# A change to a kernel

A Trainium2 kernel in raw Bass. Each change is traced through the code before it is run; then its result is given, and at the end why.

## The inputs

From the reference program:

~~~python
D_MODEL = 2048
BATCH = 1
SEQ = 256
DEPTH = 1
GRID_W = 64
CTX_LEN = 256
N_MIXERS = 3
N_LAYERS_A = (DEPTH + 2) // N_MIXERS
N_LAYERS_B = (DEPTH + 1) // N_MIXERS
N_LAYERS_C = DEPTH // N_MIXERS
NORM_EPS = 1e-6
ROPE_THETA = 10000.0
SSM_D_INNER = 2 * D_MODEL
SSM_HEAD_DIM = 64
SSM_HEADS = SSM_D_INNER // SSM_HEAD_DIM
SSM_STATE = 128
SSM_GROUPS = 8
SSM_CONV = 3
SSM_CHUNK = 128
SSM_CONV_DIM = SSM_D_INNER + 2 * SSM_GROUPS * SSM_STATE
SSM_IN_DIM = SSM_D_INNER + SSM_CONV_DIM + 2 * SSM_HEADS
HEAD_DIM = 128
WIN_HEADS = D_MODEL // HEAD_DIM
WIN_KV_HEADS = 4
WINDOW = 128
BLOCK = 128
DIFF_HEADS = D_MODEL // (2 * HEAD_DIM)
MOE_GROUPS = 4
MOE_EXPERTS_PER_GROUP = 8
MOE_EXPERTS = MOE_GROUPS * MOE_EXPERTS_PER_GROUP
MOE_TOP_K = 2
MOE_D_FF = D_MODEL // 4
MOE_BLOCK = 128
F32 = jnp.float32
kernel_name = "hybrid_ssd_swa_diffattn_hmoe_dit"
~~~

The reference program's inputs, by name, type and shape:

~~~text
x: float32 [1, 256, 2048]
c: float32 [1, 2048]
ctx: float32 [1, 256, 2048]
c_ctx: float32 [2048]
ada_w: float32 [1, 2048, 12288]
ada_b: float32 [1, 12288]
norm_g: float32 [1, 2, 2048]
ssm_w_in: float32 [1, 2048, 10368]
ssm_conv_w: float32 [1, 3, 6144]
ssm_conv_b: float32 [1, 6144]
ssm_a_log: float32 [1, 2, 64]
ssm_dt_bias: float32 [1, 2, 64]
ssm_d: float32 [1, 64]
ssm_norm_g: float32 [1, 4096]
ssm_w_out: float32 [1, 4096, 2048]
win_w_qkv: float32 [0, 2048, 3072]
win_q_g: float32 [0, 128]
win_k_g: float32 [0, 128]
win_sinks: float32 [0, 16]
win_w_out: float32 [0, 2048, 2048]
diff_w_qkv: float32 [0, 2048, 6144]
diff_q_g: float32 [0, 128]
diff_k_g: float32 [0, 128]
diff_lam: float32 [0, 4, 128]
diff_subln_g: float32 [0, 256]
diff_w_out: float32 [0, 2048, 2048]
moe_w_group: float32 [1, 2048, 4]
moe_b_group: float32 [1, 4]
moe_w_expert: float32 [1, 2048, 32]
moe_b_expert: float32 [1, 32]
moe_w_gate: float32 [1, 32, 2048, 512]
moe_w_up: float32 [1, 32, 2048, 512]
moe_w_down: float32 [1, 32, 512, 2048]
~~~

## The kernel

This version passes the check below. Parts that the changes do not touch are left out, as marked.

~~~python
from contextlib import ExitStack
import numpy as np
import concourse.bass as bass
from concourse import mybir
F32 = mybir.dt.float32
F32R = mybir.dt.float32r
I32 = mybir.dt.int32
U32 = mybir.dt.uint32
ALU = mybir.AluOpType
ACT = mybir.ActivationFunctionType
AX_X = mybir.AxisListType.X
P = 128
EPS = 1e-6
NEG = -1.0e30
CHUNKS = [("B", 0), ("C", 0), ("x", 0), ("z", 0), ("z", 1), ("x", 1), ("z", 2), ("z", 3), ("x", 2), ("x", 3)]
# ... lines 16 to 20 left out
NADA = 8
ADA_STEP = {0: 0, 1: 1, 2: 2, 3: 3, 5: 4, 6: 5, 7: 6, 8: 7}
LOADS = [("w", 0)] + [t for n in range(NCH - 1) for t in [("w", n + 1)] + ([("a", ADA_STEP[n])] if n in ADA_STEP else [])]
RAW = 3
SLOTS = 64
def build(nc, t):
    D = t["x"].shape[2]
    L = t["x"].shape[1]
    LC = t["ctx"].shape[1]
    T = L + LC
    KC = D // P
    TT = L // P
    DI = t["ssm_norm_g"].shape[1]
    IC = DI // P
    HEADS = t["ssm_d"].shape[1]
    CD = t["ssm_conv_w"].shape[2]
    GN = (CD - DI) // 2
    GROUPS = GN // P
    R = HEADS // GROUPS
    GC = IC // GROUPS
# ... lines 41 to 45 left out
    ADA1 = 2 * KC
    ADA2 = 4 * KC
# ... lines 48 to 52 left out
    DT_POS = 4 * NB1 // 2
# ... lines 54 to 57 left out
    HALF = R // 2
# ... lines 59 to 61 left out
    WC = 3 * P
# ... lines 63 to 71 left out
    def w_in_at(g, n):
        kind, c = CHUNKS[n]
        return {"z": Z0 + 512 * g + P * c, "x": X0 + 512 * g + P * c, "B": B0 + P * g, "C": C0 + P * g}[kind]
    def conv_col(g, n):
        kind, c = CHUNKS[n]
        return {"x": GC * g + c, "B": IC + g, "C": IC + GROUPS + g}[kind]
    with ExitStack() as ctx:
        def sb(name, shape, dt=F32):
            return ctx.enter_context(nc.sbuf_tensor(name, shape, dt))
        def sem(name):
            return ctx.enter_context(nc.semaphore(name))
        ident = sb("ident", [P, P])
        ones = sb("ones", [P, P])
# ... lines 85 to 88 left out
        packs = sb("packs", [P, 3, P])
        adab = packs[:, 0, 0:96]
        g0col, g1col = packs[:, 1, 96:112], packs[:, 1, 112:128]
        ngcol = packs[:, 2, 96:128]
        tapc = sb("tapc", [P, 4, 48])
        cvec = sb("cvec", [P, KC, 2])
# ... lines 95 to 97 left out
        sel = sb("sel", [P, 2])
        arow = sb("arow", [P, 512])
# ... lines 100 to 113 left out
        def at(name, kb, shape, dt=F32):
            size = int(np.prod(shape[1:])) * 4
            assert kb * KB + size <= ARENA, name
            return nc.alloc_sbuf_tensor_at(name, shape, dt, offset=base + int(kb * KB))
        hTh = at("hTh", 0, [P, KC, T], F32R)
        hTl = at("hTl", 32, [P, KC, T], F32R)
        raw = at("raw", 64, [P, RAW, D])
        whi = at("whi", 88, [P, 2, D], F32R)
        wlo = at("wlo", 104, [P, 2, D], F32R)
        xtok = at("xtok", 120, [P, 4, 512])
        xdtf = at("xdtf", 128, [P, TT, 512])
        xwf = at("xwf", 132, [P, TT, 512])
        bc = at("bc", 136, [P, R, L])
        ce = at("ce", 144, [P, R, L])
        wts = at("wts", 152, [P, R, WC])
        zs = at("zs", 164, [P, GC, L])
        dx = at("dx", 168, [P, GC, L])
        st = at("st", 172, [P, 2, 512])
# ... lines 132 to 136 left out
        th = at("th", 184, [P, 2, T])
        slx = at("slx", 188, [P, 2, T])
        cbm = at("cbm", 192, [P, 2, WC])
        ybuf = at("ybuf", 195, [P, 2, L])
        xrows = at("xrows", 120, [P, 4, D])
        xnT = at("xnT", 152, [P, KC, T])
        prow = at("prow", 184, [P, 3, P])
        sqr0 = at("sqr0", 186, [P, D])
        dtw = at("dtw", 120, [P, 8, T])
        a1rows = at("a1rows", 186, [P, 2, 512])
        cpad = at("cpad", 194, [P, KC, 32])
        drow = at("drow", 196, [P, HEADS])
        yraw = at("yraw", 0, [P, IC, L])
        yh = at("yh", 32, [P, IC, L], F32R)
# ... lines 151 to 157 stand in the diff
        shift_b = at("shift_b", 180, [P, D])
        x1 = at("x1", 0, [P, TT, D])
        h2 = at("h2", 16, [P, TT, D])
# ... lines 161 to 177 left out
        wt = [at(f"wt{j}", kb, [P, D]) for j, kb in enumerate((88, 96, 104, 112, 152, 160, 168, 176, 120, 128, 136, 144))]
# ... lines 179 to 184 left out
        slot = at("slot", 193.5, [P, P])
        itab = at("itab", 188, [1, 3 * P], I32)
        hdn = at("hdn", 190, [P, FC, SLOTS])
        blkdiag = at("blkdiag", 191, [P, 2, P])
        gtanh = at("gtanh", 191, [P, FC, SLOTS])
        gsil = at("gsil", 192, [P, FC, SLOTS])
# ... lines 191 to 199 stand in the diff
        s_const = sem("s_const")
        s_raw = [sem(f"s_raw{i}") for i in range(RAW)]
        s_ptr = sem("s_ptr")
# ... lines 203 to 210 left out
        s_ada = [sem(f"s_adaq{i}") for i in range(4)]
        s_bT = sem("s_bT")
        s_h = sem("s_h")
        s_hh = sem("s_hh")
        s_hl = sem("s_hl")
# ... lines 216 to 221 stand in the diff
        s_th = sem("s_th")
        s_prod = sem("s_prod")
        s_T = sem("s_T")
# ... lines 225 to 243 left out
        s_ebc = sem("s_ebc")
        s_wts = sem("s_wts")
        s_ce = sem("s_ce")
# ... lines 247 to 265 stand in the diff
        s_yt = sem("s_yt")
        s_yh = sem("s_yh")
        s_yl = sem("s_yl")
        s_a2 = sem("s_a2")
# ... lines 270 to 318 left out
        def a_view(slot):
            return raw[:, slot, :].rearrange("p (k n) -> p k n", k=4)
        def w_view(ring, slot):
            return ring[:, slot, :].rearrange("p (k n) -> p k n", k=KC)
        def raw_of(pos):
            return pos % RAW
        def raw_count(idx3, pos):
            return 16 * (idx3 + pos // RAW + 1)
        POS = {x: i for i, x in enumerate(LOADS)}
        def group_raw(g):
            return PRE // RAW + (len(LOADS) // RAW) * g
        @block.sync
        def _(sp):
            def front_load(pos):
                if pos == DT_POS:
                    src = w_in[:, :, DT0:DT0 + P]
                    sp.dma_start(w_view(raw, pos % RAW), src).then_inc(s_raw[pos % RAW], 16)
                    return
                a = pos - (pos > DT_POS)
                sp.dma_start(a_view(pos % RAW), ada_tile(A1_ORDER[a // 4], a % 4)).then_inc(s_raw[pos % RAW], 16)
            def front_free(pos):
                if pos == DT_POS:
                    sp.wait_ge(s_lo, 1)
                    return
                for i in range(4):
                    sp.wait_ge(s_ada[i], pos - (pos > DT_POS) + 1)
            for pos in range(PRE):
                if pos == RAW:
                    sp.dma_start(xrows[:, 0:2, :], t["x"][0].rearrange("(t p) d -> p t d", p=P)).then_inc(s_x, 16)
                    sp.dma_start(xrows[:, 2:4, :], t["ctx"][0].rearrange("(t p) d -> p t d", p=P)).then_inc(s_x, 16)
                if pos >= RAW:
                    front_free(pos - RAW)
                front_load(pos)
            def slot_free(g, pos, first):
                if pos >= RAW:
                    (kind, n), bg = LOADS[pos - RAW], g
                elif not first:
                    (kind, n), bg = LOADS[pos - RAW + len(LOADS)], g - 1
                else:
                    front_free(PRE - RAW + pos)
                    return
# ... lines 360 to 366 stand in the diff
                    if kind == "w" and CHUNKS[n] == ("z", 0):
                        src = w_in[:, :, bass.ds(g * 256 + g * 256, P)]
                    elif kind == "w":
                        src = w_in[:, :, bass.ds(w_in_at(g, n), P)]
                    else:
                        src = ada_tile(2 * g + (NB1 + n // 4), n % 4)
                    sp.dma_start(a_view(raw_of(pos)) if kind == "a" else w_view(raw, raw_of(pos)), src).then_inc(s_raw[raw_of(pos)], 16)
            group_loads(0, first=True)
            with sp.Fori(1, GROUPS) as g:
                group_loads(g)
            def y_load(g):
                for i in range(2):
# ... lines 379 to 386 stand in the diff
            for k in range(IC):
                if k < RAW:
                    bk, bn = LOADS[len(LOADS) - RAW + k]
# ... lines 390 to 396 stand in the diff
                if k == 2:
                    y_load(GROUPS - 1)
                    sp.wait_ge(s_fin2, IC)
# ... lines 400 to 403 left out
            sp.wait_ge(s_yl, IC)
            sp.wait_ge(s_yss, IC)
# ... lines 406 to 413 left out
            sp.wait_ge(s_wo, IC)
# ... lines 415 to 439 left out
            for q in range(4 * TT):
                nb, tt = q % 4, q // 4
                sp.wait_ge(s_acc2, nblk * (4 * TT) + (4 + q + 1))
                sp.dma_start(t["out"][0, tt * P:(tt + 1) * P, nb * 512:nb * 512 + 512], x1[:, tt, nb * 512:nb * 512 + 512]).then_inc(s_out[q % 2], 16)
# ... lines 444 to 446 left out
        def _(pool):
            pool.memset(ident[:, :], 0.0).then_inc(s_const, 1)
            pool.memset(ones[:, :], 1.0).then_inc(s_const, 1)
# ... lines 450 to 460 left out
            for i in range(2):
                rows = slice(HEADS * i, HEADS * (i + 1))
                pool.dma_start(cum_d[rows, :], dtw[rows, 6, 0:L]).then_inc(s_yst[i], 16)
# ... lines 464 to 470 left out
            def group_io(s):
# ... lines 472 to 474 left out
                for c in range(GC):
                    pool.wait_ge(s_fin2, GC * s + c + 1)
                    pool.dma_start(y_d[bass.ds(512 * s + P * c, P), :], ybuf[:, c % 2, :]).then_inc(s_yst[c % 2], 16)
# ... lines 478 to 487 left out
            pool.wait_ge(s_fin2, IC)
            for i, dst in enumerate((gate_b, shift_b, scale_b)):
                pool.dma_start(dst[:, :], mod_d[KC * i:KC * i + KC, :].rearrange("a b -> (a b)").partition_broadcast(P)).then_inc(s_modb, 16)
            for k in range(IC):
                if k % GC == 0:
                    pool.wait_ge(s_yld[k // GC], 16)
# ... lines 494 to 500 left out
            pool.wait_ge(s_wo, IC)
# ... lines 502 to 509 left out
        def _(act):
            ab = t["ada_b"][0].rearrange("(a b) -> a b", b=P)
            cw = t["ssm_conv_w"][0].rearrange("s (a b) -> (s a) b", b=P)
            col = lambda v: v.rearrange("(a b) -> a b", b=P)
            act.dma_start(prow[96:112, 0, :], col(t["c"][0])).then_inc(s_pack, 16)
            act.dma_start(prow[112:128, 0, :], col(t["c_ctx"])).then_inc(s_pack, 16)
            act.dma_start(prow[0:96, 0, :], ab).then_inc(s_pack, 16)
            act.dma_start(prow[0:96, 1, :], cw[0:96, :]).then_inc(s_pack, 16)
            act.dma_start(prow[96:112, 1, :], col(t["norm_g"][0, 0])).then_inc(s_pack, 16)
            act.dma_start(prow[112:128, 1, :], col(t["norm_g"][0, 1])).then_inc(s_pack, 16)
            act.dma_start(prow[0:48, 2, :], cw[96:144, :]).then_inc(s_pack, 16)
            act.dma_start(prow[48:96, 2, :], col(t["ssm_conv_b"][0])).then_inc(s_pack, 16)
            act.dma_start(prow[96:128, 2, :], col(t["ssm_norm_g"][0])).then_inc(s_pack, 16)
# ... lines 523 to 526 left out
            act.activation(cth[:, :, :], cvec[:, :, :], ACT.Tanh).then_inc(s_cvec, 1)
# ... lines 528 to 536 left out
            for tt in range(4):
                act.activation(xrows[:, tt, :], xrows[:, tt, :], ACT.Copy, scale=rstd[:, tt:tt + 1]).then_inc(s_xn, 1)
            def round_rows(j):
                for k in range(4 * j, 4 * j + 4):
                    act.wait_ge(s_h, 2 * k + 2)
                    act.activation(hTh[:, k, :], xnT[:, k, :], ACT.Copy).then_inc(s_hh, 1)
            def conv_hi(g, n):
                m = NCH * g + (n + 1)
# ... lines 545 to 551 stand in the diff
            act.activation(whi[:, 0, :], raw[:, DT_POS % RAW, :], ACT.Copy).then_inc(s_hi, 1)
            for j in range(1, len(BLOCK_PAIRS)):
                round_rows(j)
            conv_hi(0, 0)
# ... lines 556 to 565 left out
            act.activation(dtw[:, 7, 0:LC], dtw[:, 6, L:T], ACT.Exp, scale=-1.0, bias=tot[:, 0:1]).then_inc(s_dw, 1)
            def tanh_of(g, n):
                w = T if CHUNKS[n][0] in "Bx" else L
                act.wait_ge(s_drain, NCH * g + (n + 1))
                act.activation(th[:, n % 2, 0:w], cv[:, n % 2, 0:w], ACT.Tanh).then_inc(s_th, 1)
            def turn_store(g, n):
                i = TURN_AT[n]
                act.wait_ge(s_T, NTURN * g + (i + 1))
                if n == 0:
                    act.activation(btok[:, :, :], TURN[:, 0:2 * P].rearrange("p (t n) -> p t n", t=2), ACT.Copy).then_inc(s_Tev, 1)
                else:
                    c = CHUNKS[n][1]
                    act.activation(xtok[:, :, P * c:P * c + P], TURN[:, :].rearrange("p (t n) -> p t n", t=4), ACT.Copy).then_inc(s_Tev, 1)
            def decays(s, hf):
                i = 2 * s + (hf + 1)
                act.wait_ge(s_seg, i)
# ... lines 582 to 588 stand in the diff
                for n in range(NCH):
                    if w and n in (4, 9):
                        ada_row(g, n // 9)
                    if w and n + 1 < NCH and not (isinstance(g, int) and g == 0 and n == 0):
                        conv_hi(g, n + 1)
                    if w and n + 1 == NCH:
                        if not (isinstance(g, int) and g == GROUPS - 1):
# ... lines 596 to 602 left out
                    if w and n in CONV_AT:
                        width = T if CHUNKS[n][0] in "Bx" else L
                        act.wait_ge(s_win, NCH * g + (n + 2))
# ... lines 606 to 609 left out
                        col = conv_col(g, n)
                        act.activation(cv[:, n % 2, 0:width], banks[(n + 1) % 2][:, 0:width], ACT.Identity,
                                       scale=tapc[:, 1, bass.ds(col, 1)], bias=tapc[:, 3, bass.ds(col, 1)]).then_inc(s_cvA, 1)
# ... lines 613 to 616 left out
                    if ssd and n == 2:
                        act.wait_ge(s_st, s + 1)
                        act.activation(st[:, 0, :], STK[0][:, :], ACT.Copy)
                        act.activation(st[:, 1, :], STK[1][:, :], ACT.Copy).then_inc(s_stev, 1)
# ... lines 621 to 630 stand in the diff
            steps(GROUPS - 1, True, True)
            steps(GROUPS, False, True)
            for k in range(IC):
                if k % GC == 0:
                    act.wait_ge(s_yld[k // GC], 16)
                act.activation(yh[:, k, :], yraw[:, k, :], ACT.Copy, scale=ngcol[:, k:k + 1]).then_inc(s_yh, 1)
                m = M_OUT + k
                act.wait_ge(s_raw[(OUT0 + k) % RAW], 16 * ((OUT0 + k) // RAW + 1))
                if k >= 2:
                    act.wait_ge(s_wo, k - 1)
                act.activation(whi[:, m % 2, :], raw[:, (OUT0 + k) % RAW, :], ACT.Copy).then_inc(s_hi, 1)
# ... lines 642 to 649 left out
            for k in range(1, KC, 2):
                act.wait_ge(s_h2t, k + 1)
                act.activation(h2T[:, k, :], banks[k % 2][:, 0:L], ACT.Copy).then_inc(s_h2tA, 1)
            for tt in range(TT):
                act.activation(h2h[:, tt, :], h2[:, tt, :], ACT.Copy).then_inc(s_h2h, 1)
# ... lines 655 to 661 left out
            for k in range(1, KC, 2):
                act.wait_ge(s_xg, k + 1)
                act.activation(xgT[:, k, 0:ROWS], banks[4 + k % 4][:, :], ACT.Copy).then_inc(s_xgA, 1)
            act.wait_ge(s_tab, 1)
            nblk = act.value_load(itab[0:1, 2 * P:2 * P + 1], min_val=2, max_val=P)
            def expert(b):
                for h in range(2):
                    act.wait_ge(s_gu[h], b * NQ + NQ)
                act.activation(gsb[:, :], banks[0][:, :], ACT.Copy).then_inc(s_gc, 1)
# ... lines 671 to 677 left out
        def _(dve):
            chained = [0]
            def ch(ins):
                chained[0] += 1
                ins.then_inc(s_v, 1)
                dve.wait_ge(s_v, chained[0])
# ... lines 684 to 692 left out
            dve.tensor_copy(cpad[:, :, 0:2], cvec[:, :, :]).then_inc(s_cvec, 1)
            dve.tensor_reduce(sel[:, :], ident[:, :].rearrange("p (i s) -> p s i", s=32)[:, 0:2, :], AX_X, ALU.add).then_inc(s_cvec, 1)
# ... lines 695 to 701 left out
            def ada_rows(n):
                blk = A1_ORDER[n]
                for i in range(4):
                    dve.wait_ge(s_ada[i], 4 * n + 4)
# ... lines 706 to 724 left out
            def rest(k):
                dve.wait_ge(s_hh, k + 1)
                dve.tensor_tensor(hTl[:, k, :], xnT[:, k, :], hTh[:, k, :].bitcast(F32), ALU.subtract).then_inc(s_hl, 1)
# ... lines 728 to 733 left out
            def lo(m, slot, raw_tile, free=True):
                dve.wait_ge(s_hi, m + 1)
                if free:
                    dve.wait_ge(s_win, m - 1)
                dve.tensor_tensor(wlo[:, slot, :], raw_tile, whi[:, slot, :].bitcast(F32), ALU.subtract).then_inc(s_lo, 1)
            def conv_lo(g, n):
                lo(NCH * g + (n + 1), (n + 1) % 2, raw[:, raw_of(POS[("w", n)]), :],
                   free=not (isinstance(g, int) and g == 0 and n == 0))
            ada_rows(2)
            ada_rows(3)
            lo(0, 0, raw[:, DT_POS % RAW, :], free=False)
            modulated(1)
            for j in range(2, len(BLOCK_PAIRS)):
# ... lines 747 to 752 stand in the diff
            dve.wait_ge(s_win, 1)
            dve.wait_ge(s_pack, 16 * SMALL)
            dve.tensor_scalar(dtw[:, X, :], banks[0][:, :], dtb[:, 0:1], None, ALU.add).then_inc(s_dtx, 1)
# ... lines 756 to 776 left out
            dve.tensor_tensor(dtw[:, WX, 0:LC], dtw[:, WX, 0:LC], dtw[:, SP_, L:T], ALU.mult).then_inc(s_dec, 1)
# ... lines 778 to 781 left out
            def store(g, n):
                kind, c = CHUNKS[n]
# ... lines 784 to 790 left out
                else:
                    i = NTURN * g + TURN_BEFORE[n]
                    if not (isinstance(g, int) and (g == 0 and TURN_BEFORE[n] <= 0)):
                        dve.wait_ge(s_T, i)
                    dst, w = slx[:, n % 2, :], T
                dve.scalar_tensor_tensor(dst, th[:, n % 2, 0:w], 1.0, cv[:, n % 2, 0:w], ALU.add, ALU.mult).then_inc(s_prod, 1)
                if kind == "B":
                    if not (isinstance(g, int) and g == 0):
# ... lines 799 to 801 left out
            def skip_term(g, n):
                c = CHUNKS[n][1]
                dve.wait_ge(s_prod, NCH * g + (n + 1))
                dve.tensor_scalar(dx[:, c, :], slx[:, n % 2, 0:L], dcol[:, bass.ds(GC * g + c, 1)], None, ALU.mult).then_inc(s_dx, 1)
            def differences(s, hf):
# ... lines 807 to 813 stand in the diff
                        j0, j1 = (tokg[:, 2 + j, d, HALF * hf + r:HALF * hf + r + 1] for j in range(2))
                        if d == 0:
                            a, b = (0, 2 * P, 0, L), (2 * P, WC, P, L)
                        else:
                            a, b = (0, P, 0, P), (P, WC, 0, L)
                        for (o0, o1, i0, i1), cj in ((a, j0), (b, j1)):
                            last = dve.tensor_scalar(wts[:, q, o0:o1], bc[:, q, i0:i1], cj, 0.0, ALU.subtract, ALU.min)
                last.then_inc(s_seg, 1)
            def weights(s, hf):
# ... lines 823 to 825 left out
                for d in range(2):
                    w = wts[:, d * HALF:(d + 1) * HALF, :]
# ... lines 828 to 831 left out
                dve.tensor_tensor(ce[:, :, :], ce[:, :, :], cT2[:, :].unsqueeze(1).broadcast_to([P, R, L]), ALU.mult).then_inc(s_ce, 1)
            def scaled_x(s):
# ... lines 834 to 837 left out
                def heads(v):
                    return v.rearrange("p t (r e) -> p t r e", r=R)
                lat, con = heads(xtok[:, 0:2, :]), heads(xtok[:, 2:4, :])
                dve.tensor_tensor(heads(xdtf[:, :, :]), lat, by(0, 0), ALU.mult)
                dve.tensor_tensor(heads(xwf[:, :, :]), con, by(4, 0), ALU.mult)
# ... lines 843 to 849 stand in the diff
                dve.wait_ge(s_fin1, GC * s + (c + 1))
                dve.tensor_tensor(ybuf[:, c % 2, :], ybuf[:, c % 2, :], zs[:, c, :], ALU.mult).then_inc(s_fin2, 1)
            def masked(g):
# ... lines 853 to 856 left out
                dve.tensor_tensor(cbm[:, 0, 2 * P:WC], c1[:, P:L], tri_up[:, :], ALU.mult)
                dve.tensor_tensor(cbm[:, 1, 0:P], c0[:, 0:P], tri_lo[:, :], ALU.mult)
                dve.tensor_copy(cbm[:, 1, P:2 * P], c1[:, 0:P])
                dve.tensor_tensor(cbm[:, 1, 2 * P:WC], c1[:, P:L], tri_lo[:, :], ALU.mult).then_inc(s_cbm, 1)
            def drain(g, n):
                kind = CHUNKS[n][0]
                slot, bank = n % 2, banks[(n + 1) % 2]
                if kind == "z":
                    dve.wait_ge(s_win, NCH * g + (n + 2))
                    dve.tensor_scalar(cv[:, slot, 0:L], bank[:, 0:L], 0.5, None, ALU.mult).then_inc(s_drain, 1)
# ... lines 867 to 870 left out
                col = conv_col(g, n)
# ... lines 872 to 878 left out
            def steps(g, w, ssd):
                s = g - 1
                for n in range(NCH):
# ... lines 882 to 885 left out
                    if ssd and n == 0:
                        dve.tensor_copy(tokg[:, :, :, :], tokm[:, :, :, bass.ds(R * s, R)]).then_inc(s_tg, 1)
# ... lines 888 to 907 left out
                    if w and n == 7:
                        skip_term(g, 5)
                    if ssd and n in (1, 5):
# ... lines 911 to 937 stand in the diff
            with dve.Fori(1, GROUPS - 1) as g:
# ... lines 939 to 949 stand in the diff
                dve.wait_ge(s_yh, k + 1)
                dve.scalar_tensor_tensor(yl[:, k, :], yraw[:, k, :], ngcol[:, k:k + 1], yh[:, k, :].bitcast(F32),
                                         ALU.mult, ALU.subtract).then_inc(s_yl, 1)
                m = M_OUT + k
                dve.wait_ge(s_hi, m + 1)
                if k >= 2:
                    dve.wait_ge(s_wo, k - 1)
                dve.tensor_tensor(wlo[:, m % 2, :], raw[:, (OUT0 + k) % RAW, :], whi[:, m % 2, :].bitcast(F32),
                                  ALU.subtract).then_inc(s_lo, 1)
            dve.wait_ge(s_wo, IC)
            dve.wait_ge(s_modb, 48)
            dve.wait_ge(s_yss, IC)
            for q in range(8):
                tt, nb = q // 4, slice(q % 4 * 512, q % 4 * 512 + 512)
                dve.tensor_tensor(h2[:, tt, nb], banks[q][:, :], gate_b[:, nb], ALU.mult).then_inc(s_x1a, 1)
# ... lines 965 to 972 left out
            for q in range(8):
                tt, nb = q // 4, slice(q % 4 * 512, q % 4 * 512 + 512)
# ... lines 975 to 1069 left out
            def rows_of(start):
                dve.tensor_copy(xe[:, :, :], xgT[:, :, bass.ds(start, SLOTS)]).then_inc(s_xe, 1)
# ... lines 1072 to 1076 left out
            dve.tensor_scalar(blkdiag[:, 1, :], ident[:, :], rs[:, COL, 4:5], None, ALU.mult).then_inc(s_diag, 1)
# ... lines 1078 to 1087 left out
            def add_rows(b, tt):
                for nb in range(4):
                    cols = slice(512 * nb, 512 * nb + 512)
                    dve.wait_ge(s_cm[nb % 2], b * (2 * TT) + (2 * tt + nb // 2 + 1))
                    dve.tensor_tensor(x1[:, tt, cols], x1[:, tt, cols], banks[(1, 3, 6, 7)[nb]][:, :], ALU.add).then_inc(s_acc2, 1)
            def expert(b):
                both = banks[2][:, :].rearrange("p (f h n) -> p f h n", f=FC, h=2)
                first = isinstance(b, int)
# ... lines 1096 to 1119 left out
            dve.sem_inc(s_acc2, 12)
# ... lines 1121 to 1126 left out
        def _(pe):
# ... lines 1128 to 1132 left out
            def ada_block(n):
                if n >= 2:
                    pe.wait_ge(s_a1e, n - 1)
                for q in range(4):
                    a = 4 * n + q
                    pos = a + (a >= DT_POS)
                    pe.wait_ge(s_raw[pos % RAW], 16 * (pos // RAW + 1))
                    for i in range(4):
                        k = 4 * q + i
                        pe.matmul(banks[5 + n % 2][32 * i:32 * i + 32, :], cpad[:, k, :], a_view(pos % RAW)[:, i, :],
                                  start=(q == 0), stop=(q == 3), tile_position=(0, 32 * i)).then_inc(s_ada[i], 1)
            def ada_turn(n):
                blk = A1_ORDER[n]
                pe.wait_ge(s_a1e, n + 1)
                for j in range(4):
                    a = 4 * blk + j
                    last = pe.matmul(ADAK[:, 2 * a:2 * a + 2], a1rows[:, n % 2, P * j:P * j + P], sel[:, :], start=True, stop=True)
                last.then_inc(s_a1T, 1)
            def dt_part(j):
                wh, wl = w_view(whi, 0), w_view(wlo, 0)
                pe.wait_ge(s_lo, 1)
# ... lines 1154 to 1160 stand in the diff
            pe.wait_ge(s_cvec, 4)
            ada_block(0)
            ada_turn(0)
            for k in range(KC):
                if k >= 2:
                    pe.wait_ge(s_xte, k - 1)
                for tt in range(4):
                    if k == 0:
                        pe.wait_ge(s_xn, tt + 1)
                    last = pe.transpose(banks[k % 2][:, P * tt:P * tt + P], xrows[:, tt, P * k:P * k + P], ident[:, :])
# ... lines 1171 to 1174 left out
            for j in range(1, len(BLOCK_PAIRS)):
                for n in (2 * j, 2 * j + 1):
                    ada_block(n)
# ... lines 1178 to 1188 stand in the diff
                pe.wait_ge(s_dec, 1)
                for i, (q, a) in enumerate(((4, 0), (4, P), (6, 0), (6, P))):
                    pe.transpose(banks[3][:, P * i:P * i + P], dtw[:, q, a:a + P], ident[:, :])
                for i in range(2):
                    last = pe.transpose(banks[4][:, P * i:P * i + P], dtw[:, 7, P * i:P * i + P], ident[:, :])
                last.then_inc(s_dtT, 1)
                pe.wait_ge(s_tokm, 1)
            def turn(g, n):
                i = NTURN * g + TURN_AT[n]
                pe.wait_ge(s_prod, NCH * g + (n + 1))
                if not (isinstance(g, int) and g == 0 and n == 0):
# ... lines 1200 to 1207 left out
            def states(s):
                pe.wait_ge(s_xd, s + 1)
                pe.wait_ge(s_cbm, s + 1)
                for d in range(2):
                    for j in range(2):
                        rhs = xwf[:, j, :] if d == 0 else xtok[:, 2 + j, :]
                        last = pe.matmul(STK[d][:, :], btok[:, j, :], rhs, start=(j == 0), stop=(j == 1))
                last.then_inc(s_st, 1)
            def y_chunk(s, c):
                hf = c // 2
                pe.wait_ge(s_wts, 2 * s + (hf + 1))
                pe.wait_ge(s_ce, 2 * s + (hf + 1))
# ... lines 1220 to 1238 stand in the diff
                if not (isinstance(g, int) and g == 0):
                    pe.wait_ge(s_stev, g)
# ... lines 1241 to 1260 stand in the diff
                        turn(s, (8, 9)[n])
                    if ssd and n == 2:
                        states(s)
                    if w and n in (2, 4, 7):
                        turn(g, {2: 0, 4: 2, 7: 5}[n])
                    if ssd and n in (3, 6):
                        y_chunk(s, 0 if n == 3 else 2)
# ... lines 1268 to 1300 stand in the diff
            for tt in range(TT):
                last = pe.matmul(banks[0][:, tt:tt + 1], ysq[:, 1, P * tt:P * tt + P], ones[:, 0:1], start=True, stop=True)
            last.then_inc(s_yt, 1)
            pe.wait_ge(s_h2, TT)
            for k in range(KC):
                if k >= 2:
                    pe.wait_ge(s_h2tV if k % 2 == 0 else s_h2tA, k // 2)
                for tt in range(TT):
                    last = pe.transpose(banks[k % 2][:, P * tt:P * tt + P], h2[:, tt, P * k:P * k + P], ident[:, :])
# ... lines 1310 to 1339 left out
            def combine(b, tt):
                pe.wait_ge(s_gTb, b * 2)
                pe.wait_ge(s_osb, b * 2)
                for nb in range(4):
                    rows = slice(SLOTS * (nb % 2), SLOTS * (nb % 2) + SLOTS)
                    pe.wait_ge(s_acc2, b * (4 * TT) + (4 * tt + nb + 1))
                    pe.matmul(banks[(1, 3, 6, 7)[nb]][:, :], gTb[rows, P * tt:P * tt + P], osb[rows, nb // 2, :],
                              start=True, stop=True).then_inc(s_cm[nb % 2], 1)
            def expert(b):
                first = isinstance(b, int)
# ... lines 1350 to 1360 left out
                if first:
# ... lines 1362 to 1364 left out
                    pe.matmul(banks[6][:, 0:2 * P], ones[:, :], blkdiag[:, :, :].rearrange("p i n -> p (i n)"), start=True, stop=True).then_inc(s_tbl, 1)
# ... lines 1366 to 1384 left out
            for h in range(2):
                pe.sem_inc(s_cm[h], 2 * TT)
# ... lines 1387 to 1410 left out
~~~

## The check

Each version is built for the chip and then run in the instruction-level simulator with its race detector on. The run must end, and the outputs must be finite and agree with the reference within bounds. A version can fail by a data race, a semaphore race, a deadlock, NaN or inf, wrong values, a read of memory that it has not written, or a refusal by the build. The simulator fills memory that was never written with NaN and refuses most reads of bytes that still belong to an earlier tile.

## Change 1, to the kernel above

~~~diff
--- before.py
+++ after.py
@@ -151,7 +151,6 @@
         yl = at("yl", 120, [P, IC, L], F32R)
         ysq = at("ysq", 152, [P, 2, L])
         a2row = at("a2row", 154, [ADA2, P])
-        ada2 = at("ada2", 157, [P, ADA2])
         a2c = at("a2c", 156, [P, ADA2])
         gate_b = at("gate_b", 164, [P, D])
         scale_b = at("scale_b", 172, [P, D])
@@ -191,9 +190,9 @@
         banks = [ctx.enter_context(nc.psum_tensor(f"bank{i}", [P, 512], F32)) for i in range(8)]
         TURN, CBK, STK = banks[3], banks[4], [banks[5], banks[4]]
         ADAK = banks[2]
+        ADAC = banks[6][:, L:L + 16]
         cum_d = nc.dram_tensor("cum_d", (P, L), F32, kind="Internal").ap()
         y_d = nc.dram_tensor("y_d", (DI, L), F32, kind="Internal").ap()
-        mod2_d = nc.dram_tensor("mod2_d", (ADA2 // 4, 512), F32, kind="Internal").ap()
         mod_d = nc.dram_tensor("mod_d", (ADA2, P), F32, kind="Internal").ap()
         s_pack = sem("s_pack")
         s_x = sem("s_x")
@@ -216,6 +215,7 @@
         s_hi = sem("s_hi")
         s_lo = sem("s_lo")
         s_win = sem("s_win")
+        s_wh = sem("s_wh")
         s_drain = sem("s_drain")
         s_cvA = sem("s_cvA")
         s_cvB = sem("s_cvB")
@@ -247,19 +247,16 @@
         s_xd = sem("s_xd")
         s_st = sem("s_st")
         s_stev = sem("s_stev")
-        s_y = sem("s_y")
+        s_y = [sem(f"s_y{h}") for h in range(2)]
         s_fin1 = sem("s_fin1")
         s_fin2 = sem("s_fin2")
         s_yst = [sem(f"s_yst{i}") for i in range(2)]
         s_a1e = sem("s_a1e")
         s_a1T = sem("s_a1T")
-        s_acc = sem("s_acc")
-        s_ada2 = sem("s_ada2")
+        s_azero = sem("s_azero")
         s_asum = sem("s_asum")
         s_adaev = sem("s_adaev")
         s_ads = sem("s_ads")
-        s_a2in = sem("s_a2in")
-        s_a2p = sem("s_a2p")
         s_yld = [sem(f"s_yld{i}") for i in range(GROUPS)]
         s_ysq = sem("s_ysq")
         s_yss = sem("s_yss")
@@ -360,7 +357,8 @@
                 if kind == "w":
                     sp.wait_ge(s_lo, NCH * bg + (n + 2))
                 else:
-                    sp.wait_ge(s_ada2, NADA * bg + (n + 1))
+                    for i in range(4):
+                        sp.wait_ge(s_ada[i], NADA * bg + (ADA1 + n + 1))
             def group_loads(g, first=False):
                 for pos, (kind, n) in enumerate(LOADS):
                     slot_free(g, pos, first)
@@ -379,8 +377,6 @@
                     sp.wait_ge(s_yst[i], 16 * 2 * (g + 1) + 16)
                 sp.dma_start(yraw[:, GC * g:GC * g + GC, :],
                              y_d[512 * g:512 * g + 512, :].rearrange("(c p) t -> p c t", p=P)).then_inc(s_yld[g], 16)
-            sp.wait_ge(s_ads, 16 * 2 * GROUPS)
-            sp.dma_start(arow[0:ADA2, 0:P], mod2_d.rearrange("a (b p) -> (a b) p", p=P)).then_inc(s_a2in, 16)
             sp.wait_ge(s_win, M_OUT)
             for g in range(GROUPS - 1):
                 y_load(g)
@@ -390,7 +386,8 @@
                     if bk == "w":
                         sp.wait_ge(s_lo, NCH * (GROUPS - 1) + bn + 2)
                     else:
-                        sp.wait_ge(s_ada2, NADA * (GROUPS - 1) + bn + 1)
+                        for i in range(4):
+                            sp.wait_ge(s_ada[i], NADA * (GROUPS - 1) + ADA1 + bn + 1)
                 else:
                     sp.wait_ge(s_lo, M_OUT + k - RAW + 1)
                 sp.dma_start(raw[:, (OUT0 + k) % RAW, :], w_out[k]).then_inc(s_raw[(OUT0 + k) % RAW], 16)
@@ -545,7 +542,7 @@
                 pos = POS[("w", n)]
                 act.wait_ge(s_raw[raw_of(pos)], raw_count(group_raw(g), pos))
                 if not (isinstance(g, int) and g == 0 and n == 0):
-                    act.wait_ge(s_win, m - 1)
+                    act.wait_ge(s_wh, m - 1)
                 act.activation(whi[:, (n + 1) % 2, :], raw[:, raw_of(pos), :], ACT.Copy).then_inc(s_hi, 1)
             round_rows(0)
             act.wait_ge(s_raw[DT_POS % RAW], 16 * (DT_POS // RAW + 1))
@@ -582,7 +579,8 @@
                 act.activation(wts[:, :, :], wts[:, :, :], ACT.Exp).then_inc(s_expw, 1)
                 act.wait_ge(s_bc, 32 * i)
                 if hf == 1:
-                    act.wait_ge(s_y, GC * s + 2)
+                    for h in range(2):
+                        act.wait_ge(s_y[h], GC * s + 2)
                 act.activation(ce[:, :, :], bc[:, :, :], ACT.Exp).then_inc(s_ebc, 1)
             def steps(g, w, ssd):
                 s = g - 1
@@ -621,10 +619,11 @@
                     if w and n in (2, 4, 7):
                         turn_store(g, {2: 0, 4: 2, 7: 5}[n])
             def ada_row(g, j):
-                act.wait_ge(s_asum, 2 * g + (j + 1))
-                act.activation(arow[0:1, :], ADAK[0:1, :], ACT.Copy).then_inc(s_adaev, 1)
-                act.wait_ge(s_adaev, 2 * g + (j + 1))
-                act.dma_start(mod2_d[bass.ds(2 * g + j, 1), :], arow[0:1, :]).then_inc(s_ads, 16)
+                for i in range(4):
+                    act.wait_ge(s_ada[i], NADA * g + (ADA1 + 4 * j + 4))
+                if not (isinstance(g, int) and g == 0 and j == 0):
+                    act.wait_ge(s_asum, 2 * g + j)
+                act.activation(arow[:, :], ADAK[:, :], ACT.Copy).then_inc(s_adaev, 1)
             steps(0, True, False)
             with act.Fori(1, GROUPS - 1) as g:
                 steps(g, True, True)
@@ -747,6 +746,7 @@
                 ada_rows(2 * j)
                 ada_rows(2 * j + 1)
                 modulated(j)
+            dve.memset(ADAK[:, :], 0.0).then_inc(s_azero, 1)
             conv_lo(0, 0)
             conv_lo(0, 1)
             X, E, U, LN, SP_, LA, CUM, WX = range(8)
@@ -807,7 +807,8 @@
                 i = 2 * s + (hf + 1)
                 dve.wait_ge(s_bc, 32 * i)
                 if hf == 1:
-                    dve.wait_ge(s_y, GC * s + 2)
+                    for h in range(2):
+                        dve.wait_ge(s_y[h], GC * s + 2)
                 for d in range(2):
                     for r in range(HALF):
                         q = d * HALF + r
@@ -843,7 +844,8 @@
                 dve.tensor_tensor(lat, lat, by(0, 1), ALU.mult)
                 dve.tensor_tensor(con, con, by(4, 1), ALU.mult).then_inc(s_xd, 1)
             def finish(s, c):
-                dve.wait_ge(s_y, GC * s + (c + 1))
+                for h in range(2):
+                    dve.wait_ge(s_y[h], GC * s + (c + 1))
                 dve.wait_ge(s_dx, GC * s + (c + 1))
                 dve.wait_ge(s_yst[c % 2], 32 * s + (16 * (c // 2) + 16))
                 dve.tensor_tensor(ybuf[:, c % 2, :], banks[6 + c % 2][:, 0:L], dx[:, c, :], ALU.add).then_inc(s_fin1, 1)
@@ -911,27 +913,16 @@
                         weights(s, n // 5)
                     if w and n == 8:
                         masked(g)
-                    if w and n in ADA_STEP:
-                        ada_tile_sum(g, ADA_STEP[n])
                     if w:
                         drain(g, n)
+                    if w and n in (6, 9):
+                        ada_columns(g, n // 9)
                     if ssd and n == 1:
                         scaled_x(s)
-            def ada_tile_sum(g, n):
-                pos = POS[("a", n)]
-                dve.wait_ge(s_raw[raw_of(pos)], raw_count(group_raw(g), pos))
-                if n % 4 == 0 and not (isinstance(g, int) and g == 0 and n == 0):
-                    dve.wait_ge(s_ads, 32 * g + 4 * n)
-                for i in range(4):
-                    rows, ck = a_view(raw_of(pos))[:, i, :], cvec[:, 4 * (n % 4) + i, 0:1]
-                    if n % 4 == 0 and i == 0:
-                        last = dve.tensor_scalar(arow[:, :], rows, ck, None, ALU.mult)
-                    else:
-                        dve.wait_ge(s_acc, 32 * g + (4 * n + i))
-                        last = dve.scalar_tensor_tensor(arow[:, :], rows, ck, arow[:, :], ALU.mult, ALU.add)
-                    last.then_inc(s_acc, 1)
-                dve.wait_ge(s_acc, 32 * g + (4 * n + 4))
-                dve.sem_inc(s_ada2, 1)
+            def ada_columns(g, j):
+                dve.wait_ge(s_asum, 2 * g + (j + 1))
+                col = packs[:, 0, bass.ds(GROUPS * g + (ADA1 + 4 * j), 4)]
+                dve.tensor_tensor(col, ADAC[:, 8 * j:8 * j + 8:2], col, ALU.add).then_inc(s_ads, 1)
             dve.wait_ge(s_tokm, 1)
             dve.wait_ge(s_const, 6)
             steps(0, True, False)
@@ -939,11 +930,10 @@
                 steps(g, True, True)
             steps(GROUPS - 1, True, True)
             steps(GROUPS, False, True)
-            dve.wait_ge(s_a2p, 1)
-            ch(dve.tensor_tensor(ada2[:, :], banks[3][:, 256:256 + ADA2], adab[:, ADA1:ADA1 + ADA2], ALU.add))
-            dve.tensor_copy(a2c[:, :], ada2[:, :]).then_inc(s_a2, 1)
+            dve.wait_ge(s_ads, 2 * GROUPS)
+            dve.tensor_copy(a2c[:, :], adab[:, ADA1:ADA1 + ADA2]).then_inc(s_a2, 1)
             dve.wait_ge(s_a2, 1)
-            dve.scalar_tensor_tensor(a2c[:, 2 * KC:3 * KC], ada2[:, 2 * KC:3 * KC], 1.0, g1col, ALU.add, ALU.mult).then_inc(s_a2, 1)
+            dve.scalar_tensor_tensor(a2c[:, 2 * KC:3 * KC], a2c[:, 2 * KC:3 * KC], 1.0, g1col, ALU.add, ALU.mult).then_inc(s_a2, 1)
             dve.wait_ge(s_a2T, 1)
             dve.tensor_copy(a2row[:, :], banks[3][0:ADA2, 0:P]).then_inc(s_a2r, 1)
             for k in range(IC):
@@ -1154,7 +1144,9 @@
                 for k in range(4 * j, 4 * j + 4):
                     pe.wait_ge(s_hl, k + 1)
                     pe.matmul(banks[0][:, :], wh[:, k, :], hTh[:, k, :], start=(k == 0), stop=False)
-                    pe.matmul(banks[0][:, :], wh[:, k, :], hTl[:, k, :], start=False, stop=False)
+                    last = pe.matmul(banks[0][:, :], wh[:, k, :], hTl[:, k, :], start=False, stop=False)
+                    if k == KC - 1:
+                        last.then_inc(s_wh, 1)
                     last = pe.matmul(banks[0][:, :], wl[:, k, :], hTh[:, k, :], start=False, stop=(k == KC - 1))
                 if j == len(BLOCK_PAIRS) - 1:
                     last.then_inc(s_win, 1)
@@ -1178,11 +1170,14 @@
                     ada_turn(n)
                 dt_part(j - 1)
             dt_part(len(BLOCK_PAIRS) - 1)
-            def project(bank, slot, width, inc):
+            def project(bank, slot, width, inc, m):
                 wh, wl = w_view(whi, slot), w_view(wlo, slot)
                 for k in range(KC):
                     pe.matmul(bank[:, 0:width], wh[:, k, :], hTh[:, k, 0:width], start=(k == 0), stop=False)
-                    pe.matmul(bank[:, 0:width], wh[:, k, :], hTl[:, k, 0:width], start=False, stop=False)
+                    last = pe.matmul(bank[:, 0:width], wh[:, k, :], hTl[:, k, 0:width], start=False, stop=False)
+                last.then_inc(s_wh, 1)
+                pe.wait_ge(s_lo, m + 1)
+                for k in range(KC):
                     last = pe.matmul(bank[:, 0:width], wl[:, k, :], hTh[:, k, 0:width], start=False, stop=(k == KC - 1))
                 last.then_inc(inc, 1)
             def dt_turn():
@@ -1220,19 +1215,21 @@
                 pe.wait_ge(s_stev, s + 1)
                 if c >= 2:
                     pe.wait_ge(s_fin1, GC * s + (c - 1))
-                for r in (2 * c, 2 * c + 1):
-                    o = banks[6 + c % 2][64 * (r % 2):64 * (r % 2) + 64, 0:L]
-                    hs = slice(64 * r, 64 * r + 64)
-                    for d in range(2):
-                        q = d * HALF + r % HALF
-                        pe.matmul(o, st[:, d, hs], ce[:, q, :], start=(d == 0), stop=False)
-                        if d == 0:
-                            pe.matmul(o, xdtf[:, 0, hs], wts[:, q, 0:2 * P], start=False, stop=False)
-                            pe.matmul(o[:, P:L], xdtf[:, 1, hs], wts[:, q, 2 * P:WC], start=False, stop=False)
-                        else:
-                            pe.matmul(o[:, 0:P], xtok[:, 0, hs], wts[:, q, 0:P], start=False, stop=False)
-                            last = pe.matmul(o, xtok[:, 1, hs], wts[:, q, P:WC], start=False, stop=True)
-                last.then_inc(s_y, 1)
+                heads = []
+                for h in range(2):
+                    r = 2 * c + h
+                    heads.append((banks[6 + c % 2][64 * h:64 * h + 64, 0:L], slice(64 * r, 64 * r + 64), r % HALF))
+                for d in range(2):
+                    for o, hs, r in heads:
+                        pe.matmul(o, st[:, d, hs], ce[:, d * HALF + r, :], start=(d == 0), stop=False)
+                for o, hs, r in heads:
+                    pe.matmul(o, xdtf[:, 0, hs], wts[:, r, 0:2 * P], start=False, stop=False)
+                for o, hs, r in heads:
+                    pe.matmul(o[:, P:L], xdtf[:, 1, hs], wts[:, r, 2 * P:WC], start=False, stop=False)
+                for o, hs, r in heads:
+                    pe.matmul(o[:, 0:P], xtok[:, 0, hs], wts[:, HALF + r, 0:P], start=False, stop=False)
+                for h, (o, hs, r) in enumerate(heads):
+                    pe.matmul(o, xtok[:, 1, hs], wts[:, HALF + r, P:WC], start=False, stop=True).then_inc(s_y[h], 1)
             def c_times_b(g):
                 pe.wait_ge(s_bT, g + 1)
                 pe.wait_ge(s_prod, NCH * g + 2)
@@ -1241,20 +1238,37 @@
                 for j in range(2):
                     last = pe.matmul(CBK[:, L * j:L * j + L], bT[:, P * j:P * j + P], cT[:, :], start=True, stop=True)
                 last.then_inc(s_cb, 1)
+            def ada_tile_sum(g, j):
+                pos = POS[("a", j)]
+                pe.wait_ge(s_raw[raw_of(pos)], raw_count(group_raw(g), pos))
+                if j % 4 == 0:
+                    if isinstance(g, int) and g == 0 and j == 0:
+                        pe.wait_ge(s_azero, 1)
+                    else:
+                        pe.wait_ge(s_adaev, 2 * g + j // 4)
+                for i in range(4):
+                    pe.matmul(ADAK[32 * i:32 * i + 2, :], cvec[:, 4 * (j % 4) + i, :], a_view(raw_of(pos))[:, i, :],
+                              start=(j % 4 == 0), stop=(j % 4 == 3), tile_position=(0, 32 * i)).then_inc(s_ada[i], 1)
+            def ada_columns(g, j):
+                pe.wait_ge(s_adaev, 2 * g + (j + 1))
+                if not (isinstance(g, int) and g == 0):
+                    pe.wait_ge(s_ads, 2 * g + (j - 1))
+                for i in range(4):
+                    last = pe.matmul(ADAC[:, 8 * j + 2 * i:8 * j + 2 * i + 2], arow[:, P * i:P * i + P], sel[:, :], start=True, stop=True)
+                last.then_inc(s_asum, 1)
             def steps(g, w, ssd):
                 s = g - 1
                 for n in range(NCH):
                     if w:
                         m = NCH * g + (n + 1)
                         pe.wait_ge(s_hi, m + 1)
-                        pe.wait_ge(s_lo, m + 1)
                         if isinstance(g, int) and g == 0 and n == 0:
                             pass
                         elif isinstance(g, int) and g == 0 and n == 1:
                             pe.wait_ge(s_dtx, 1)
                         else:
                             pe.wait_ge(s_drain, NCH * g + (n - 1))
-                        project(banks[(n + 1) % 2], (n + 1) % 2, T if CHUNKS[n][0] in "Bx" else L, s_win)
+                        project(banks[(n + 1) % 2], (n + 1) % 2, T if CHUNKS[n][0] in "Bx" else L, s_win, m)
                         if isinstance(g, int) and g == 0 and n == 1:
                             dt_turn()
                     if ssd and n in (0, 1):
@@ -1268,33 +1282,33 @@
                         y_chunk(s, 1 if n == 3 else 3)
                     if w and n == 7:
                         c_times_b(g)
-                    if w and n in (3, 8):
-                        pe.wait_ge(s_acc, 32 * g + (16 if n == 3 else 32))
-                        pe.matmul(ADAK[0:1, :], ones[:, 0:1], arow[:, :], start=True, stop=True).then_inc(s_asum, 1)
+                    if w and n in ADA_STEP:
+                        ada_tile_sum(g, ADA_STEP[n])
+                    if w and n in (5, 9):
+                        ada_columns(g, n // 9)
             steps(0, True, False)
             with pe.Fori(1, GROUPS - 1) as g:
                 steps(g, True, True)
             steps(GROUPS - 1, True, True)
             steps(GROUPS, False, True)
-            pe.wait_ge(s_a2in, 16)
             pe.wait_ge(s_Tev, NTURN * GROUPS)
-            pe.transpose(banks[3][:, 256:256 + ADA2], arow[0:ADA2, 0:P], ident[0:ADA2, 0:ADA2]).then_inc(s_a2p, 1)
             pe.wait_ge(s_a2, 2)
             pe.transpose(banks[3][0:ADA2, 0:P], a2c[:, :], ident[:, :]).then_inc(s_a2T, 1)
-            pe.wait_ge(s_adaev, 2 * GROUPS)
             pe.wait_ge(s_stev, GROUPS)
             pe.wait_ge(s_a2r, 1)
             pe.wait_ge(s_fin1, IC)
             for k in range(IC):
                 m = M_OUT + k
-                pe.wait_ge(s_yl, k + 1)
-                pe.wait_ge(s_lo, m + 1)
-                for tt in range(TT):
-                    ys_, yls = yh[:, k, P * tt:P * tt + P], yl[:, k, P * tt:P * tt + P]
-                    for a, ring, first, final in ((ys_, whi, True, False), (ys_, wlo, False, False), (yls, whi, False, True)):
+                for ys_, seen, ring in ((yh, s_yh, whi), (yl, s_yl, whi), (yh, s_lo, wlo)):
+                    if ring is wlo:
+                        pe.wait_ge(s_lo, m + 1)
+                    else:
+                        pe.wait_ge(seen, k + 1)
+                        pe.wait_ge(s_hi, m + 1)
+                    for tt in range(TT):
                         for nb in range(4):
-                            last = pe.matmul(banks[4 * tt + nb][:, :], a, ring[:, m % 2, 512 * nb:512 * nb + 512],
-                                             start=(k == 0 and first), stop=(k == IC - 1 and final))
+                            last = pe.matmul(banks[4 * tt + nb][:, :], ys_[:, k, P * tt:P * tt + P], ring[:, m % 2, 512 * nb:512 * nb + 512],
+                                             start=(k == 0 and ys_ is yh and ring is whi), stop=(k == IC - 1 and ring is wlo))
                 last.then_inc(s_wo, 1)
             pe.wait_ge(s_yss, IC)
             pe.wait_ge(s_x1a, 1)
~~~

### Trace

1. Hunks in order.
   - `ada2`, `mod2_d` and their semaphores go. `ADAC = banks[6][:, L:L + 16]` is new, as are `s_wh`, `s_azero` and a two-element `s_y`.
   - SP frees "a" slots on `s_ada[0..3]` and drops the `mod2_d` load.
   - ACT's `conv_hi` waits `s_wh`. `ada_row` copies all of `ADAK` (bank 2) to `arow`.
   - DVE gains a memset of `ADAK`, two-semaphore waits in `finish` and `differences`, and `ada_columns` adding `ADAC` into `packs`. `a2c` is built in place.
   - PE splits `project` in two, reorders `y_chunk`, takes over `ada_tile_sum` and `ada_columns`, and reorders the output projection.

2. Slot counts for "a" tiles. The front has 8 blocks of 4 tiles, one increment per `s_ada[i]` each, so 32 = `ADA1`. Group g, tile j then reaches 8g + 32 + j + 1, which is exactly SP's wait `NADA * bg + (ADA1 + n + 1)`. ACT's wait for j=0 in group 0 is 36, and for j=1 it is 40: four tiles and eight tiles. The counts agree.

3. Early release of `whi`. `project` m increments `s_wh` to m+1 before it waits `s_lo`, so `s_wh >= m - 1` shows that PE is done with slot m%2 but not that DVE's `lo(m-2)` has read it. Can ACT overwrite `whi` under that subtract?
   The load order is w0 0, w1 1, a0 2, w2 3, a1 4, w3 5, a2 6, w4 7, a3 8, w5 9, w6 10, a4 11, w7 12, a5 13, w8 14, a6 15, w9 16, a7 17. `conv_hi` also waits `s_raw`, and SP starts that load only after freeing every position up to p−3, with `s_lo` at `NCH * bg + (n + 2)`.
   w(n−2) must lie at least 3 back: w2/w0 is 3, w6/w4 is 3, w7/w5 is 3, next w0/w8 is 4, next w1/w9 is 3. All hold, so `sp.wait_ge(s_lo, ...)` through the raw load orders the overwrite. For m=2, slot 0 belonged to dt, whose `dt_part` waited `s_lo` 1 before its matmuls. The early release survives.

4. `wlo`: `lo` still waits `s_win` m−1, and `s_win` follows the wl matmuls. The output projection starts each bank only at k=0 with `yh`×`whi`, ends at k=31 with `wlo`, and `s_wo` follows all three phases; the first `whi` reuse there is behind `sp.wait_ge(s_win, M_OUT)` through `y_load`. Nothing found.

5. The new `ADAK` sum. Stationary `cvec[:, k, :]` is [128, 2]; the outputs are rows 32i and 32i+1, one quadrant per i, so the four start flags do not clear one another's bits (the Trainium skill's PSUM page gives zero regions per bank and quadrant). Rows 2 to 31 of each quadrant are read by `act.activation(arow[:, :], ADAK[:, :], ...)`; `dve.memset(ADAK[:, :], 0.0)` wrote them, and PE waits `s_azero` before tile 0. `sel` has ones where p%32 is 0 or 1, so the column matmul sums the four quadrants. Restart for j=4 waits `s_adaev` 2g+1, and for j=0 of the next group 2g+2. `arow` reuse waits `s_asum`. Rows and order are sound. The readers of `ADAK` before the memset are in omitted lines, not guessed at.

6. Column addresses. Block 2g+j holds 4 columns, so the target is 32 + 8g + 4j; `GROUPS * g` is 8g because GROUPS is 8. The last is 32+56+4 = 92 to 95, inside `adab`. `ADAC[:, 8j:8j+8:2]` picks the `c` column of each pair. One PSUM input and one SBUF input is legal on DVE. Column reuse: j=0 waits `s_ads` 2g−1, j=1 waits 2g, each the count after the same j of the previous group. Bytes are ordered.

7. Liveness of the new waits. `ada_row` j=0 on ACT at step 4 needs tile 3, summed by PE at step 3. PE's columns at step 5 need that copy, and DVE's step 6 needs those columns. At step 9, ACT copies after tile 7 from PE step 8, PE makes columns after `project`, DVE adds. No cycle appears in the printed lines.

8. `a2c` at 156 KB lies inside `wts` (152 to 164). The old `s_a2p` wait followed the PE's last `y_chunk`; is it replaced? `finish(7, 3)` waits both `s_y[h]` at 32, which follows the last `wts` reads, and it precedes the `a2c` copy on DVE provided that it stands in `steps`, whose call lines are partly omitted. The in-place `a2c` update waits `s_a2` 1. The removed `s_adaev` wait is implied by `s_a2`, which follows `s_ads`, `s_asum` and `s_adaev`.

9. `y_chunk` order. Heads sit in partitions 0–63 and 64–127, so their starts are in different quadrants. Each head starts once at d=0 and ends with its own `s_y[h]`. `finish` waits both at GC·s+c+1. Four increments per group and head match.

10. Now bank 6 itself. `ADAC` takes columns 256 to 271; `y_chunk` for c=0 and c=2 writes `banks[6 + c % 2]`, columns 0 to 255, on the same four quadrants. The Trainium skill's PSUM page says that two engines on one bank and quadrant at the same time collide even at disjoint columns, with reads counted. What keeps DVE's read of `ADAC` apart from PE's writes?
    Take g=1, s=0, step 6. PE runs `project` for n=6, which raises `s_win` to 18, then goes into `y_chunk(0, 2)`, with waits `s_wts` 2, `s_ce` 2, `s_stev` 1, `s_fin1` 1. None names `s_ads`.
    DVE in its step 6 runs `drain(1, 6)`: a "z" chunk, waiting that same `s_win` 18, then `ada_columns(1, 0)`, which waits `s_asum` 3. PE raised that at step 5. DVE then issues `dve.tensor_tensor(col, ADAC[:, 0:8:2], col, ALU.add)` on bank 6.

11. Does an indirect edge close it? `s_wts` and `s_ce` for half 1 come from `weights(s, n//5)`; its guard is among omitted lines, but n//5 as a half index with the visible pair (1, 5) puts it at step 5 rather than after step 6's `ada_columns`. `s_fin1` 1 is `finish(0, 0)`, whose call line is omitted; only if it stood after `ada_columns` in step 6 or later would it order the pair. The increment for the read is `s_ads`, and PE next waits it at step 9. In the other direction, `s_asum` 3 precedes `y_chunk(0, 2)` and says nothing of it. Both engines are released by the same projection, and the read follows one short drain while PE streams twelve matmuls into the bank.

12. A second instance: PE's `ada_columns(1, 0)` at step 5 writes bank 6 without waiting `s_fin1`, while `finish(0, 0)` reads bank 6. It waits `s_adaev` and `s_ads` only, and the step's `project` waits `s_drain` 14, the drain of n=3. Whether `finish(0, 0)` precedes that drain is in omitted lines, so this one is only possible.

13. Weighing: arithmetic, counts and the `whi` release hold. Step 10 is the strongest fault: sharing bank 6 gives `ADAC` byte separation but no bank separation, first possible in group 1. The remaining doubt is the unseen place of `finish`. The forecast is a PSUM bank conflict between DVE's `ADAC` read and PE's `y_chunk` writes.

Verdict before the run: it fails with a data race (chance of passing: 30 in 100).

### Result

The version failed with a data race.

~~~text
PsumBankConflict: PSUM bank conflict (core 0): PE WRITE(bank6) and the earlier DVE READ(bank6) both use PSUM bank 6, partitions 0-31, and nothing orders them: the earlier instruction is DVE instruction #209 and engine PE is only synchronized with DVE instructions through #208.
Prior Instruction I-2395 : DVE TensorTensor wait:S[s_yst0]>=R[DVE_tmp_2392] out=[dt.float32@ybuf_71_set:[[512, 128], [1, 256]]] in=[dt.float32@bank6_set:[[512, 128], [1, 256]], dt.float32@dx_61_set:[[1024, 128], [1, 256]]] op=AluOpType.add  update:S[s_fin1]++1
Current Instruction I-4907 :  PE Matmult wait:S[s_ads]>=R[PE_tmp_4904] out=[dt.float32@bank6_set+256:[[512, 128], [1, 2]]] in=[dt.float32@sel_set:[[2, 128], [1, 2]], dt.float32@arow_set:[[512, 128], [1, 128]]] start_tensor_calc=True stop_tensor_calc=True tile_size=(128, 128) tile_position=(0, 0) 
~~~

## Trying a fix

Step 12 found this: DVE #209, reading `dx` and `bank6` and updating `s_fin1`, is `finish(s, 0)`; the `bank6+256` matmul is `ada_columns(g, 0)`, and PE knows DVE only through #208. This repair puts `s_fin1` before both column writes, and `s_ads` before step 10's `y_chunk`.

~~~diff
--- before.py
+++ after.py
@@ -916,5 +916,5 @@
                     if w:
                         drain(g, n)
-                    if w and n in (6, 9):
+                    if w and n in (5, 9):
                         ada_columns(g, n // 9)
                     if ssd and n == 1:
@@ -1254,4 +1254,5 @@
                 if not (isinstance(g, int) and g == 0):
                     pe.wait_ge(s_ads, 2 * g + (j - 1))
+                    pe.wait_ge(s_fin1, GC * (g - 1) + (2 * j + 1))
                 for i in range(4):
                     last = pe.matmul(ADAC[:, 8 * j + 2 * i:8 * j + 2 * i + 2], arow[:, P * i:P * i + P], sel[:, :], start=True, stop=True)
@@ -1279,4 +1280,6 @@
                         turn(g, {2: 0, 4: 2, 7: 5}[n])
                     if ssd and n in (3, 6):
+                        if w and n == 6:
+                            pe.wait_ge(s_ads, 2 * g + 1)
                         y_chunk(s, 0 if n == 3 else 2)
                         y_chunk(s, 1 if n == 3 else 3)
~~~

The `s_fin1` counts 4s+1 and 4s+3 order the bank 6 reads of chunks 0 and 2 before the column writes; `s_ads` 2g+1 orders the column read before chunk 2. Reading at DVE step 5 keeps that wait ahead of `finish(s, 2)`. The main risk is a deadlock if `finish(s, 2)` stands after DVE's step 9 columns, which is unlikely since `zs` is refilled by then. Another hidden race remains possible. Chance of passing: 76 in 100.

The patched version passed the check.

The run confirms that the patched version passes; it was not run on a chip. The patch cures the fault: `s_fin1` and `s_ads` waits order both pairs, and bank 6 stays shared. It gives up slack: DVE now waits for the first columns at step 5, not 6. The move and the second `s_fin1` count were not tested alone. "`zs` is refilled by then" guessed at left-out lines.

## Why change 1 failed

The deciding rule is in the Trainium skill's PSUM page: order is owed per bank and quadrant, so disjoint columns do not help. Before the change bank 6 held no `ADAC`; the next PE write there after `finish(s, 0)` was `y_chunk(s, 2)`, behind its own `s_fin1` wait. A chip would be harmed if the accesses overlapped: that page measures `PSUM_COLLISION` and wrong reads even at disjoint columns. Chip timing: not run.

The trace in hindsight. The verdict, a data race over bank 6, was right; the pair it forecast was not the one reported. Step 12 named the reported pair but called it "only possible"; the verdict rested on step 10's pair, DVE's `ADAC` read against `y_chunk`, which the message does not name. That pair is likely unordered too, and no run tested it alone; the patched version orders it with an `s_ads` wait at step 6.

Step 11, "its guard is among omitted lines", is false: `if ssd and n in (1, 5):` is printed directly above `weights(s, n // 5)`. Step 11, "PE next waits it at step 9", misleads: that wait is for 2 when g=1, while the read gives 3, first awaited at step 5 of g=2.

Steps 8, 11 and 12 leaned on left-out calls of `finish`; the first result settles that `finish(s, 0)` is not ordered before PE's column write at step 5.

To carry over. When a change puts a result into spare columns of a PSUM bank already in use, check its writes and reads against every other engine's access to that bank and quadrant, and find the semaphore wait, or the chain of waits, that orders each pair.
